# A change to a kernel

A Trainium2 kernel in Tile. Each change is traced through the code before it is run; then its result is given, and at the end why.

## The inputs

From the reference program:

~~~python
D_MODEL = 1024
BATCH = 1
SEQ = 256
DEPTH = 1
GRID_W = 64
CTX_LEN = 256
MLA_HEADS = 8
MLA_NOPE = 64
MLA_ROPE = 32
MLA_QK = MLA_NOPE + MLA_ROPE
MLA_V = 64
Q_LORA = 384
KV_LORA = 256
NA_HEADS = 8
NA_DIM = 64
NA_WIN_H = 8
NA_WIN_W = 16
MIX_WIDTH = MLA_HEADS * MLA_V + NA_HEADS * NA_DIM
Q_COLS = Q_LORA + NA_HEADS * NA_DIM
KV_COLS = KV_LORA + MLA_ROPE + 2 * NA_HEADS * NA_DIM
N_GROUPS = 4
EXPERTS_PER_GROUP = 4
N_EXPERTS = N_GROUPS * EXPERTS_PER_GROUP
TOP_K_IN_GROUP = 2
D_EXPERT = 512
Q_BLOCK = 128
ROPE_THETA = 10000.0
NORM_EPS = 1e-6
MASK_VALUE = -1e30
CHUNK = 64
D_MIX = D_MODEL
HEAD_DIM = 64
N_HEADS_A = 8
N_HEADS_B = 8
D_A = N_HEADS_A * HEAD_DIM
D_B = N_HEADS_B * HEAD_DIM
SG_BLOCK = 128
D_FF = 2816
CONV_W = 3
EPS = 1e-6
D_IN = 2 * D_A + 3 * D_B + N_HEADS_B
_drawn_inputs = setup_inputs
def setup_inputs(seed=0):
    out = dict(first_inputs(seed))
    for name, value in second_inputs(seed + 1).items():
        if name != "x":
            out[name + "_2"] = value
    return out
def setup_inputs(seed=0):
    import zlib
    import numpy as np
    out = dict(_drawn_inputs(seed))
    spreads = {}
    factors = {'b_mod': 2.728,
     'norm_attn_g': 8.0,
     'norm_ffn_g': 4.956,
     'q_a_norm_g': 8.0,
     'kv_a_norm_g': 8.0,
     'na_rel_bias': 4.467,
     'b_router_group': 8.0,
     'b_router_expert': 8.0,
     'norm_mix_g_2': 3.508,
     'sg_ln_g_2': 7.938,
     'norm_ffn_g_2': 11.191,
     'b_conv_2': 22.955,
     'norm_final_g_2': 21.554,
     'sg_b_2': 3.254}
    for name, (base, spread) in spreads.items():
        noise = np.random.default_rng([zlib.crc32(name.encode()), seed]).standard_normal(out[name].shape)
        drawn = base * np.exp(spread * noise) if base else spread * noise
        out[name] = __import__('jax').numpy.asarray(drawn.astype(out[name].dtype))
    for name, factor in factors.items():
        out[name] = (out[name] * factor).astype(out[name].dtype)
    return out
~~~

## The kernel

This version passes the check below. Parts that the changes do not touch are left out, as marked.

~~~python
import math
from contextlib import ExitStack
import numpy as np
import concourse.bass as bass
import concourse.tile as tile
from concourse import mybir
F32 = mybir.dt.float32
F32R = mybir.dt.float32r
I32 = mybir.dt.int32
AF = mybir.ActivationFunctionType
OP = mybir.AluOpType
AX = mybir.AxisListType
PSUM = bass.MemoryType.PSUM
P = 128
D = 1024
KD = 8
T = 256
# ... lines 18 to 20 left out
CAP = 64
# ... lines 22 to 24 left out
class Cols:
    def __init__(self):
        self.at, self.parts, self.n = {}, [], 0
    def add(self, name, a):
        a = np.asarray(a)
        if a.shape[0] < P:
            a = np.concatenate([a, np.zeros((P - a.shape[0],) + a.shape[1:], a.dtype)])
        a = a.reshape(P, -1)
        self.at[name] = (self.n, self.n + a.shape[1])
        self.parts.append(a)
        self.n += a.shape[1]
    def array(self):
        return np.ascontiguousarray(np.concatenate(self.parts, axis=1))
def _consts():
    c, ca, cz = Cols(), Cols(), Cols()
    f = np.float32
    c.add("ident", np.eye(P, dtype=f))
    t = np.arange(P)
    c.add("sel", (t[:, None] % 32 == np.arange(2)[None, :]).astype(f))
    c.add("before", (t[:, None] < t[None, :]).astype(f))
    s = np.arange(T)
    cz.add("upto0", (t[:, None] <= s[None, :]).astype(f))
    cz.add("upto1", (t[:, None] + P <= s[None, :]).astype(f))
    cz.add("causal", np.where(t[None, :] <= t[:, None], 0.0, NEG).astype(f))
    cz.add("pick", -(t[:, None] % 32 == np.arange(8)[None, :]).astype(f))
    q = np.arange(P) % 64
    k = np.arange(64)
    st = np.clip(q - 8, 0, 48)
    ok = (k[None, :] >= st[:, None]) & (k[None, :] < st[:, None] + 16)
    ca.add("win", np.where(ok, 0.0, NEG).astype(f))
    half = 16
    inv = (f(10000.0) ** (-np.arange(0, half, 2, dtype=f) / f(half))).astype(f)
    pos = np.arange(T)
    ang = np.concatenate([(pos // 64).astype(f)[:, None] * inv, (pos % 64).astype(f)[:, None] * inv], axis=1)
    cos, sin = np.cos(ang).astype(f), np.sin(ang).astype(f)
# ... lines 60 to 66 stand in the diff
    v = np.asarray(v).reshape(-1, P)
    return v.T
def _mmaj(w):
    k, m = w.shape[0] // P, w.shape[1] // P
    a = w.reshape(k, P, m, P).transpose(2, 1, 0, 3).reshape(m, P, k * P)
# ... lines 72 to 77 left out
def _pad(a):
    return np.concatenate([a, np.zeros((P, 2048 - a.shape[1]), a.dtype)], axis=1)[None]
# ... lines 80 to 91 left out
PRE_LAG = 2
DECAY_AT = ['', '', 't', 'c', '', 'd0', 'd4', '']
WARM_Z = 8
NORM_AT = (0, 2)
ATTEND = ['d2 s0 g1 g0 s1', 'd6 g2 g3', 's2', 's3', '', '', '', '']
# ... lines 97 to 103 stand in the diff
         "B6 C5 B7 A7 C6 C7")
MANUAL = {mybir.EngineType.PE}
WPB = 2
RAW = 4
BIG = 13
def layout(i):
    g = {k: np.asarray(v) for k, v in i.items()}
# ... lines 111 to 116 stand in the diff
    v.add("b_mod", _col(g["b_mod"][0]))
    for n in ("norm_attn_g", "q_a_norm_g", "norm_ffn_g", "kv_a_norm_g", "norm_mix_g_2", "norm_ffn_g_2"):
        v.add(n, _col(g[n][0]))
    v.add("final_norm_g", _col(g["final_norm_g"]))
# ... lines 121 to 124 left out
    br = np.concatenate([g["b_router_group"][0], g["b_router_expert"][0]])
    v.add("b_router", np.broadcast_to(br, (P, 20)))
# ... lines 127 to 129 left out
    out["vec"] = v.array()
    VEC_AT.update(v.at)
    out["xT"] = np.ascontiguousarray(g["x"][0].T.reshape(KD, P, T).transpose(1, 0, 2))
    out["cT"] = np.ascontiguousarray(g["ctx"][0].T.reshape(KD, P, T).transpose(1, 0, 2))
# ... lines 134 to 136 left out
    out["wmod"] = np.ascontiguousarray(np.concatenate([m1, m23], axis=0))
# ... lines 138 to 145 left out
        _pad(np.concatenate([q2, kr2], axis=1)),
# ... lines 147 to 155 left out
    out["wA"] = np.ascontiguousarray(np.concatenate(wa, axis=0))
    rb = np.pad(g["na_rel_bias"][0][:, 4:11].transpose(1, 0, 2), ((0, 0), (0, 0), (48, BW - 48 - 31)))
    out["relb"] = np.tile(rb.reshape(1, -1), (64, 1))
    we = np.empty((NE, 6, P, 2048), np.float32)
# ... lines 160 to 162 left out
    out["wE"] = we
# ... lines 164 to 174 left out
    ]
    out["wC"] = np.ascontiguousarray(np.concatenate(wc, axis=0))
    out["sgw"] = np.ascontiguousarray(g["sg_w_2"][0].transpose(2, 0, 1))
    out["sgb"] = np.ascontiguousarray(g["sg_b_2"][0])
# ... lines 179 to 185 stand in the diff
    mm = nc.tensor.matmul
    dbg = dbg or {}
    def dump(name, ap):
        if name in dbg:
            nc.sync.dma_start(dbg[name], ap)
    with ExitStack() as top:
        def pool(st, name, bufs=1, side="left", **kw):
            return st.enter_context(tc.tile_pool(name=name, bufs=bufs, side=side, reuse_waits="tile", **kw))
        cp = pool(top, "cp")
        pool(top, "gapW").tile([P, 16], F32, name="gapW")
        wp = pool(top, "wp", bufs=WPB)
        pool(top, "gapH").tile([P, 16], F32, name="gapH")
        ho = pool(top, "ho")
        rawp = pool(top, "rawp", bufs=RAW, side="right")
        psp = top.enter_context(tc.tile_pool(name="psp", bufs=8, space=PSUM))
        top.enter_context(tc.manual_schedule(engines=MANUAL))
        X = cp.tile([P, KD, T], F32, name="X")
        V = cp.tile([P, vec.shape[1]], F32, name="V")
        C = cp.tile([P, consts.shape[1]], F32, name="C")
        vcut, ccut = vat["norm_attn_g"][1], cat["sel"][1]
        nc.sync.dma_start(V[:, :vcut], vec[:, :vcut])
        nc.sync.dma_start(X, xT)
        nc.gpsimd.dma_start(C[:, :ccut], consts[:, :ccut])
# ... lines 209 to 211 left out
        def warm(func, after_):
            follow(nc.scalar.activation(junk, eps, func), after_)
# ... lines 214 to 220 left out
        def cst(name):
            a, b = cat[name]
            return C[:, a:b]
        ident = cst("ident")
# ... lines 225 to 233 left out
        after = [None]
        hold = []
        def follow(d, e):
            tc.add_manual_dep(d.ins, e.ins.name, order_only, reason="first things first")
# ... lines 238 to 242 left out
        def pieces(n, cuts):
            return [(n * i // cuts, n * (i + 1) // cuts) for i in range(cuts)]
        def load(src, n=2048, pl=None, cuts=1):
            t = (pl or rawp).tile([P, 2048], F32, name=nm_("raw"), tag="raw")
            for a, b in pieces(n, cuts):
                queue(nc.sync.dma_start(t[:, a:b], src[:, a:b]))
            return t
        splitpools = [wp]
        turn = [0]
        def split(src, n=2048, pl=None):
            return halves(load(src, n, pl), n)
        def halves(raw, n=2048, slots=None, step=1024, on=None):
            out = []
            for a in range(0, n, step):
                b = min(a + step, n)
                if slots is None:
                    pl = splitpools[turn[0] % len(splitpools)]
                    turn[0] += 1
                    hl = pl.tile([P, 2048], F32R, name=nm_("w"), tag="w")
                else:
                    hl = slots.tile([P, 2048], F32R, name=nm_("whl"), tag="raw")
                h, l = hl[:, :1024], hl[:, 1024:]
                hc = nc.scalar.copy(h[:, : b - a], raw[:, a:b])
                after[0] = (on or nc.vector).tensor_sub(l[:, : b - a], raw[:, a:b], h[:, : b - a])
                if hold:
# ... lines 268 to 270 left out
                    follow(hc, g[0])
                    follow(after[0], g[1])
                out.append((h, l))
            return out
        def pairhl(name):
            return (ho.tile([P, KD, T], F32R, name=name + "H", tag="tH"), ho.tile([P, KD, T], F32R, name=name + "L", tag="tL"))
# ... lines 277 to 281 left out
        def moe_chunk(i):
            p, r = divmod(i, 12)
            return wE[2 * p + r % 2, r // 2]
        def square_sum(acc_, m, src, pl, tag):
            if m == 0:
                nc.scalar.activation(acc_, src, AF.Square)
            else:
                sq = pl.tile([P, acc_.shape[-1]], F32, name=nm_("sq"), tag=tag)
                return nc.scalar.activation(sq, src, AF.Square), nc.vector.tensor_add(acc_, acc_, sq)
        def rstd_cols(sums, n, col):
# ... lines 292 to 295 left out
            return nc.scalar.activation(col, pc[:, :nb], AF.Sqrt, bias=eps, scale=1.0 / n), nc.vector.reciprocal(col, col)
        def spread(col):
            nb = col.shape[-1]
            pb = bank()
            for b in range(nb):
                mm(pb[:, b * P:(b + 1) * P], col[:, b:b + 1].to_broadcast([P, P]), ident, start=True, stop=True)
            return pb
        sr = ExitStack()
        with ExitStack() as sa:
            ap = pool(sa, "ap")
            big = pool(sr, "big", bufs=BIG, side="right")
            def bigt(shape, name, dt=F32):
                n = int(np.prod(shape[1:]))
                t = big.tile([P, 2048], dt, name=name, tag="raw")
                t = t[:shape[0], :n]
                if len(shape) == 3:
                    return t.rearrange("p (a b) -> p a b", a=shape[1])
                if len(shape) == 4:
                    return t.rearrange("p (a b c) -> p a b c", a=shape[1], b=shape[2])
                return t
# ... lines 316 to 349 left out
            with ExitStack() as sp:
# ... lines 351 to 376 left out
                col = pp.tile([P, 4], F32, name="colA")
# ... lines 378 to 397 left out
                def gemv(c):
                    raw = mraw[c] if c in mraw else load(wmod[c])
# ... lines 400 to 422 left out
                def ready_w(group):
                    c = {"A": 0, "B": 3, "C": 4}[group]
                    raw = wraw[c] if c in wraw else load(wA[c])
# ... lines 426 to 548 left out
            lexp = [None]
# ... lines 550 to 553 left out
                pt = ar.tile([P, 512], F32, name=nm_("P"), tag="P", bufs=LEAD + 1)
# ... lines 555 to 558 left out
            class Unit:
# ... lines 560 to 579 left out
                def turn(self):
                    pt = bank()
                    for kb in range(4):
                        nc.tensor.transpose(pt[:, kb * P:(kb + 1) * P], self.p[:, kb * P:(kb + 1) * P], ident)
                    self.pS = ar.tile([P, 512], F32, name=nm_("pS"), tag="pS", bufs=4)
                    nc.scalar.copy(self.pS, pt)
            def values(ua, ub):
                pair, b, na = ua.pair, ua.b, ua.na
                tb = slice(b * P, (b + 1) * P)
# ... lines 589 to 597 left out
            def attend(na, fills, every, extra):
# ... lines 599 to 604 left out
                for i, u in enumerate(us):
# ... lines 606 to 627 left out
            def ukv_v(b):
                ps = bank()
                tb = slice(b * P, (b + 1) * P)
# ... lines 631 to 635 left out
            def uq(g):
                ws_ = halves(load(wA[10 + g], 1152), 1152, step=768)
                for b in range(2):
                    pqs[b, g] = bank()
                    tb = slice(b * P, (b + 1) * P)
# ... lines 641 to 646 left out
            def uq_rope(b, g):
                cb = cs[:, b:b + 1].to_broadcast([P, 4, 16])
                sb_ = sn[:, b:b + 1].to_broadcast([P, 4, 16])
                qt = ar.tile([P, 4, 96], F32, name=nm_("qt"), tag="qt", bufs=2)
# ... lines 651 to 653 left out
                for lo, ca, cb_, op in ((64, cb, sb_, OP.subtract), (80, sb_, cb, OP.add)):
                    ta = ar.tile([P, 4, 16], F32, name=nm_("ta"), tag="ta", bufs=1)
                    tb_ = ar.tile([P, 4, 16], F32, name=nm_("tb"), tag="tb", bufs=1)
# ... lines 657 to 661 left out
            def uq_turn(b, g):
                pt = bank()
                for j in range(4):
                    nc.tensor.transpose(pt[:96, j * P:(j + 1) * P], qts[b, g][:, j], ident)
                gates.append(nc.scalar.activation(QM[:, 4 * g:4 * g + 4, b * P:(b + 1) * P], pt[:96].rearrange("p (j t) -> p j t", j=4), AF.Copy,
                                                  scale=96 ** -0.5))
            ukv = []
            def fill(what):
                for w in what.split():
# ... lines 671 to 677 left out
                    else:
                        if not ukv:
                            ukv.extend(split(wA[9]))
# ... lines 681 to 694 left out
            bigB = [None]
# ... lines 696 to 698 left out
            def moe_next():
                i = moe_q[0]
                moe_q[0] += 1
                n = i - len(KIND)
# ... lines 703 to 709 stand in the diff
                    tc.add_manual_dep(d.ins, (used[n] if n >= 0 else moe_gate[0]).ins.name, complete, reason="prefetch")
                return t
            w_raw = {c: load(wA[c]) for c in (12, 13)}
            w_raw.update({c: load(wA[c]) for c in (14, 15)})
            ws = {}
            def w_out_tile(c0, ks, m, then=None):
# ... lines 716 to 719 left out
                for i, k in enumerate(ks):
                    s = slice((m % 2) * 512 + i * P, (m % 2) * 512 + (i + 1) * P)
                    mm3(ps[:, :T], (h[:, s], l[:, s]), (oH[:, k], oL[:, k]), i == 0, i == 3)
                nc.vector.scalar_tensor_tensor(X[:, m], ps[:, :T], mod2[:, m:m + 1], X[:, m], op0=OP.mult, op1=OP.add)
# ... lines 724 to 734 left out
        sb = ExitStack()
        bp = pool(sb, "bp")
        br = pool(sb, "br", bufs=2)
        bigB.append(pool(sb, "bigB", bufs=3))
# ... lines 739 to 744 stand in the diff
        ws[14], ws[15] = halves(w_raw[14]), halves(w_raw[15], slots=bigB[-1])
        wr = vv("w_router").rearrange("p (k n) -> p k n", n=20)
        wrG = sgt[:, 0:160].rearrange("p (k n) -> p k n", n=20)
        nc.vector.tensor_mul(wrG, wr, G2.unsqueeze(2).to_broadcast([P, KD, 20]))
        wrS = sgt[:, 160:320].rearrange("p (k n) -> p k n", n=20)
        nc.vector.tensor_mul(wrS, wr, mod2[:, 8:16].unsqueeze(2).to_broadcast([P, KD, 20]))
# ... lines 751 to 753 left out
        tks = {}
        acc2 = mix[:, 0:T]
        sqs = [mix[:, T:2 * T], mix[:, 2 * T:3 * T]]
# ... lines 757 to 778 left out
        for g in range(2):
            for b in range(2):
                tks[g, b] = bank()
                for k in range(4):
                    nc.tensor.transpose(tks[g, b][:, k * P:(k + 1) * P], X[:, 4 * g + k, b * P:(b + 1) * P], ident)
        ready.extend(moe_next() for _ in range(len(KIND) - moe_q[0]))
        dump("x1", X)
        with sb:
            def small(shape, name, dt=F32):
                return bp.tile([P] + shape, dt, name=name)
            def bc(ap_, n):
                return ap_.unsqueeze(len(ap_.shape)).to_broadcast(list(ap_.shape) + [n])
            col = small([2], "colB")
            for b in range(2):
                sq_ = nc.scalar.activation(col[:, b:b + 1], lgs[b][:, 32:33], AF.Sqrt, bias=eps, scale=1.0 / D)
            warm(AF.Exp, sq_)
            nc.vector.reciprocal(col, col)
            L, ex = [sgt[:, o:o + 40].rearrange("p (b g j) -> p b g j", b=2, j=4) for o in (320, 360)]
            for b in range(2):
                nc.vector.scalar_tensor_tensor(L[:, b].rearrange("p g j -> p (g j)"), lgs[b][:, 0:20], col[:, b:b + 1], lg0, op0=OP.mult, op1=OP.add)
            gF = vv("final_norm_g")
            nc.vector.tensor_mul(gFM, gF, vv("norm_mix_g_2"))
            prio = cst("prio").rearrange("p (b g j) -> p b g j", b=2, j=4)
            mx_ = small([2, 5], "mx_")
# ... lines 803 to 812 stand in the diff
            oh = small([2, 5, 4], "oh")
            nc.vector.tensor_tensor(oh, e1, bc(mx_, 4), op=OP.is_equal)
            d2 = small([2, 5, 4], "d2")
            nc.vector.scalar_tensor_tensor(d2, oh, NEG, L, op0=OP.mult, op1=OP.add)
            mx2 = small([2, 5], "mx2")
            nc.vector.tensor_reduce(mx2, d2, axis=AX.X, op=OP.max)
            nc.vector.tensor_tensor(e1, d2, bc(mx2, 4), op=OP.is_equal)
            nc.vector.tensor_mul(e1, e1, prio)
            nc.vector.tensor_reduce(mx2, e1, axis=AX.X, op=OP.max)
            nc.vector.tensor_tensor(e1, e1, bc(mx2, 4), op=OP.is_equal)
# ... lines 823 to 825 left out
            sel = small([2, 4, 4], "sel")
            nc.vector.tensor_mul(sel, top, bc(goh, 4))
            self_ = sel.rearrange("p b g j -> p (b g j)")
            sel = sel.rearrange("p b g j -> p b (g j)")
            rk = bank()
            mm(rk[:, 0:32], cst("before"), self_, start=True, stop=False)
            mm(rk[:, 16:32], ones, sel[:, 0], start=False, stop=True)
            place = small([2, 16], "place")
            nc.vector.scalar_tensor_tensor(place, sel, -1000.0, rk[:, 0:32].rearrange("p (b n) -> p b n", b=2), op0=OP.mult, op1=OP.add)
# ... lines 835 to 847 stand in the diff
            nc.vector.tensor_reduce(den[:, :, 0:1], ex[:, :, 0:1], axis=AX.X, op=OP.add)
            nc.vector.reciprocal(den, den)
            cw = small([2, 4], "cw")
# ... lines 851 to 857 stand in the diff
                mm(rk2[:, 0:16], ones, sel[:, 1], start=False, stop=True)
                most = small([1], "most")
# ... lines 860 to 866 stand in the diff
                    nc.tensor.transpose(ot[:16, b * P:(b + 1) * P], over[:, b], ident)
                nc.vector.tensor_copy(ovT, ot[:16, :T])
                nc.gpsimd.dma_start(ovD, ovT)
                dump("comb", comb)
            mosti = small([1], "mosti", I32)
            ovD = tc.dram_tile([16, T], F32, name="ovD")
            pend = None
            def combine(yH, yL, ST, then=None):
                for m in range(KD):
# ... lines 876 to 878 left out
                    mm(o, yH[:, m * P:(m + 1) * P], ST, start=True, stop=False)
                    mm(o, yL[:, m * P:(m + 1) * P], ST, start=False, stop=True)
                    if m % 2 == 1:
                        for mi in (m - 1, m):
                            e = nc.vector.scalar_tensor_tensor(X[:, mi], ps[:, (mi % 2) * T:(mi % 2 + 1) * T], mod2[:, 24 + mi:25 + mi], X[:, mi],
                                                               op0=OP.mult, op1=OP.add)
# ... lines 885 to 893 left out
            YY = bigt([P, 2, D], "YY", F32R)
            yH, yL = YY[:, 0], YY[:, 1]
            def affine(dst, src, k, on_vector):
                if on_vector:
                    nc.vector.tensor_scalar(dst, src, G2[:, k:k + 1], mod2[:, 8 + k:9 + k], op0=OP.mult, op1=OP.add)
                else:
                    nc.scalar.activation(dst, src, AF.Identity, scale=G2[:, k:k + 1], bias=mod2[:, 8 + k:9 + k])
# ... lines 901 to 910 stand in the diff
            for p in range(8):
                def pairmm(ps, c0):
                    for hf in range(2):
                        wa, wb = next_pair()
                        for kk in range(4):
                            k = 4 * hf + kk
                            s = slice(kk * 512, (kk + 1) * 512)
                            la = mm(ps[0:64], XE[:, k, 0:64], wa[:, s], start=k == 0, stop=k == KD - 1)
                            lb = mm(ps[64:128], XE[:, k, 64:128], wb[:, s], start=k == 0, stop=k == KD - 1)
                        freed(la, lb)
                if p == 1:
                    late_routing()
                pg = bank()
# ... lines 924 to 943 stand in the diff
                for hf in range(2):
                    o = slice(hf * 256, hf * 256 + 256)
                    nc.vector.scalar_tensor_tensor(sg[:, o], sg[:, o], wt, pu[:, o], op0=OP.mult, op1=OP.mult)
                for hf in range(2):
                    o = slice(hf * 256, hf * 256 + 256)
                    pt = bank()[:, :256]
                    for i in range(2):
                        nc.tensor.transpose(pt[:, i * P:(i + 1) * P], hd[:, 2 * hf + i], ident)
                    nc.scalar.copy(sg[:, o], pt)
                if p < 7:
                    slots_of(p + 1)
                    gather(p + 1)
                pd = [bank(), bank()]
                for hf in range(2):
                    wa, wb = next_pair()
                    for ff in range(2):
                        f = 2 * hf + ff
                        for n in range(2):
                            s = slice(ff * D + n * 512, ff * D + (n + 1) * 512)
# ... lines 963 to 965 left out
                for n in range(2):
                    o = slice(n * 512, (n + 1) * 512)
                    ylast = (nc.scalar.copy(yH[:, o], pd[n]), nc.vector.tensor_sub(yL[:, o], pd[n], yH[:, o]))
                pend = (yH, yL, ST)
                if p == 2:
# ... lines 971 to 983 stand in the diff
                        with tc.For_i(0, NE, 1) as e:
                            nc.gpsimd.dma_start(cr, ovD[bass.ds(e, 1)].to_broadcast([P, T]))
                            def dload(c):
                                t = fw[c % 2]
                                nc.sync.dma_start(t, wE[bass.ds(e, 1), c].rearrange("o p n -> p (o n)"))
                                return t
                            wg = [dload(0), dload(1)]
                            for f in range(4):
                                pg = bank()
                                for k in range(KD):
                                    s = slice((k % 4) * 512 + f * P, (k % 4) * 512 + (f + 1) * P)
# ... lines 995 to 997 left out
                            for f in range(4):
                                pu = bank()
                                for k in range(KD):
                                    s = slice((k % 4) * 512 + f * P, (k % 4) * 512 + (f + 1) * P)
# ... lines 1002 to 1005 left out
                            for m in range(KD):
                                ps = bank()
                                for f in range(4):
                                    s = slice((f % 2) * D + m * P, (f % 2) * D + (m + 1) * P)
                                    mm(ps[:, :T], wd[f // 2][:, s], hid[:, f], start=f == 0, stop=f == 3)
# ... lines 1011 to 1017 stand in the diff
                pre.append((hl[:, :1024], hl[:, 1024:]))
                return nc.scalar.copy(pre[i][0], raw0[:, i * 1024:(i + 1) * 1024])
            def pre_low(i, on):
                return on.tensor_sub(pre[i][1], raw0[:, i * 1024:(i + 1) * 1024], pre[i][0])
            def operands(k, e):
                if k in PRE_AT:
                    follow(pre_high(PRE_AT.index(k)), hlast[0])
                follow(e, hlast[1])
                hlast[0] = nc.scalar.activation(hH[:, k], X[:, k], AF.Copy, scale=gFM[:, k:k + 1])
# ... lines 1027 to 1031 left out
            for i, on in enumerate((nc.vector, nc.gpsimd)):
                low = pre_low(i, on)
                if i == 0:
                    follow(low, hlast[1])
                    hlast[1] = low
            for k in range(KD):
                if k in ON_POOL:
                    xg = sqs[ON_POOL.index(k) % 2]
                    nc.gpsimd.tensor_mul(xg, X[:, k], gFM[:, k:k + 1].to_broadcast([P, T]))
                    nc.gpsimd.tensor_sub(hL[:, k], xg, hH[:, k])
                else:
                    d = nc.vector.scalar_tensor_tensor(hL[:, k], X[:, k], gFM[:, k:k + 1], hH[:, k], op0=OP.mult, op1=OP.subtract)
                    follow(d, hlast[1])
# ... lines 1045 to 1049 left out
        with ExitStack() as sc:
            rawC = pool(sc, "rawC", bufs=2, side="right")
            wpC = pool(sc, "wpC", bufs=2, side="right")
            splitpools[:] = [wpC, wpC, wp, wp]
# ... lines 1054 to 1056 left out
            cr = pool(mst, "cr1", bufs=2)
            seq = [rawp, rawp, rawC, rawp, rawp, rawC]
            wq = [0]
            def csplit(i):
# ... lines 1061 to 1063 left out
                return split(wC[i], pl=seq[wq[0] % 6])
            def proj2_pair(wa, wb, lag):
                ps = [bank(), bank()]
                for _, i, k in sorted([(k, 0, k) for k in range(KD)] + [(k + lag, 1, k) for k in range(KD)]):
                    h, l = (wa, wb)[i]
                    s = slice(k * P, (k + 1) * P)
# ... lines 1070 to 1077 left out
            def proj2(hl):
                ps = bank()
                h, l = hl
                for k in range(KD):
                    s = slice(k * P, (k + 1) * P)
                    mm3(ps[:, :T], (h[:, s], l[:, s]), (hH[:, k], hL[:, k]), k == 0, k == KD - 1)
                return ps
            def tokproj(c0, meanwhile={}):
                pw = [bank(), bank()]
                for c in range(2):
                    ch = csplit(c0 + c)
                    for kk in range(4):
                        k = 4 * c + kk
                        h, l = ch[kk // 2]
                        s = slice((kk % 2) * 512, (kk % 2 + 1) * 512)
                        for b in range(2):
                            tb = slice(b * P, (b + 1) * P)
# ... lines 1095 to 1099 left out
            nc.gpsimd.dma_start(lnr, sgln[0:1].to_broadcast([P, 512]))
            sbr = mx.tile([P, 4, P], F32, name="sbr")
            sbv = sgb.rearrange("(j two) t -> two j t", two=2)
            for r in range(2):
                nc.gpsimd.dma_start(sbr[64 * r:64 * r + 64], sbv[r:r + 1].to_broadcast([64, 4, P]))
            sw = mx.tile([P, 8, P], F32, name="sw")
            nc.gpsimd.dma_start(sw, sgw)
            nc.gpsimd.memset(sw[64:128, :, 0:64], 0.0)
            CZ = mx.tile([P, constsZ.shape[1]], F32, name="CZ")
            nc.gpsimd.dma_start(CZ, constsZ)
# ... lines 1110 to 1120 left out
            def squares(k):
                sq = acc2 if k == 0 else dec.rearrange("p a b -> p (a b)")[:, (k % 6) * 512:(k % 6 + 1) * 512].rearrange("p (a b) -> p a b", a=2)
                nc.scalar.activation(sq[:, 0], X[:, k], AF.Square)
                nc.scalar.activation(sq[:, 1], X[:, k], AF.Square, scale=gF[:, k:k + 1])
# ... lines 1125 to 1133 left out
            for k in range(KD):
                s = slice(k * 8, (k + 1) * 8)
# ... lines 1136 to 1140 left out
            def norms():
# ... lines 1142 to 1145 left out
                nc.vector.tensor_scalar(r1c, pc[:, 0:2], 1.0 / D, EPS, op0=OP.mult, op1=OP.add)
# ... lines 1147 to 1208 left out
            def gate_tok(pw):
                for b in range(2):
                    nc.scalar.activation(va[:, b * 8:(b + 1) * 8].rearrange("p g d -> p (g d)"), pw[b], AF.Gelu,
                                         scale=rzc[:, b:b + 1])
                st = mx.tile([P, 16], F32, name="st")
# ... lines 1214 to 1301 left out
            for b in range(2):
                nc.scalar.activation(vb[:, b], pw[b], AF.Copy, scale=rzc[:, b:b + 1])
            wt = csplit(10) + csplit(11)
            pss = [bank() for _ in range(4)]
            def w_out_part(i, part):
                h, l = wt[i]
                for k in range(4 * part, 4 * part + 4):
                    s = slice(k * P, (k + 1) * P)
# ... lines 1310 to 1315 left out
            for k in range(KD):
                nc.vector.scalar_tensor_tensor(X[:, k], X[:, k], gF[:, k:k + 1], r1, op0=OP.mult, op1=OP.mult)
# ... lines 1318 to 1321 left out
            for c in range(0, 4, 2):
                if c:
                    wt = csplit(10 + c) + csplit(11 + c)
                    pss = [bank() for _ in range(4)]
                for i in range(4):
# ... lines 1327 to 1331 left out
                    flast = (nc.scalar.activation(fH[:, m], X[:, m], AF.Copy, scale=gN[:, m:m + 1]),
                             nc.vector.scalar_tensor_tensor(fL[:, m], X[:, m], gN[:, m:m + 1], fH[:, m], op0=OP.mult, op1=OP.subtract))
# ... lines 1334 to 1339 left out
            for k in range(KD):
                for b in range(2):
                    mm(yo[b][k // 4][:, (k % 4) * P:(k % 4 + 1) * P], X[:, k, b * P:(b + 1) * P], ident, start=k % 4 == 0, stop=False)
# ... lines 1343 to 1345 left out
            sq_ = nc.scalar.activation(colD, pc[:, 0:2], AF.Sqrt, bias=eps, scale=1.0 / D)
# ... lines 1347 to 1350 left out
            cr = pool(sc, "cr2", bufs=2)
            pool(sc, "gapD").tile([P, 16], F32, name="gapD")
            wpD = pool(sc, "wpD", bufs=4)
            hH, hL = fH, fL
            rD = cc.tile([P, T], F32, name="rD")
            gfr = cc.tile([P, D], F32, name="gfr")
            nc.gpsimd.dma_start(gfr, gfin[0:1].to_broadcast([P, D]))
            wcv = vv("w_conv").rearrange("p (j n) -> p j n", j=3)
            bcv = vv("b_conv")
            def ff_up(i):
# ... lines 1361 to 1366 left out
                for v, ps in enumerate(pss):
                    n = i + NF * v
                    a = cr.tile([P, T], F32, name=f"a{i}{v}", tag="a", bufs=6)
                    t = cr.tile([P, T], F32, name=f"t{i}{v}", tag="t", bufs=4)
                    nc.vector.tensor_mul(t, ps[:, :T], rD)
                    nc.scalar.activation(a, t, AF.Identity, bias=bcv[:, n:n + 1], scale=wcv[:, 2, n:n + 1])
                    nc.vector.scalar_tensor_tensor(a[:, 1:], t[:, 0:T - 1], wcv[:, 1, n:n + 1], a[:, 1:], op0=OP.mult, op1=OP.add)
                    nc.vector.scalar_tensor_tensor(a[:, 2:], t[:, 0:T - 2], wcv[:, 0, n:n + 1], a[:, 2:], op0=OP.mult, op1=OP.add)
# ... lines 1375 to 1379 left out
                mH = cr.tile([P, T], F32R, name=f"mH{i}", tag="mH", bufs=3)
                mL = cr.tile([P, T], F32R, name=f"mL{i}", tag="mL", bufs=3)
# ... lines 1382 to 1384 left out
            def ff_down(i, m):
# ... lines 1386 to 1388 left out
                for b in range(2):
                    tb = slice(b * P, (b + 1) * P)
                    for n in range(2):
                        s = slice(n * 512, (n + 1) * 512)
# ... lines 1393 to 1406 left out
            for b in range(2):
                s2 = cr.tile([P, 2], F32, name=f"s2{b}", tag="s2")
                sm = cr.tile([P, 1], F32, name=f"sm{b}", tag="sm")
                yt = cr.tile([P, D], F32, name=f"yt{b}", tag="yt")
                for n in range(2):
                    o = slice(n * 512, (n + 1) * 512)
                    sq = cr.tile([P, 512], F32, name=f"fsq{b}{n}", tag="fsq")
                    d = nc.scalar.activation(sq, yo[b][n], AF.Square, accum_out=s2[:, n:n + 1])
                    if b:
                        follow(d, root)
                    scaled = nc.vector.tensor_mul(yt[:, o], yo[b][n], gfr[:, o])
                follow(scaled, nc.vector.tensor_add(sm, s2[:, 0:1], s2[:, 1:2]))
                root = nc.scalar.activation(sm, sm, AF.Sqrt, bias=eps, scale=1.0 / D)
                nc.vector.reciprocal(sm, sm)
                nc.vector.tensor_scalar(yt[:, 0:512], yt[:, 0:512], sm, None, op0=OP.mult)
                nc.sync.dma_start(out[b * P:(b + 1) * P, 0:512], yt[:, 0:512])
# ... lines 1423 to 1429 stand in the diff
    arrays = layout(inputs)
    nc = _bacc.Bacc("TRN2", target_bir_lowering=False, num_devices=1)
    args, feed = {}, {}
    for name in _INS:
        feed[f"in_{name}"] = arrays[name]
        args[name] = nc.dram_tensor(f"in_{name}", arrays[name].shape, F32, kind="ExternalInput").ap()
    args["out"] = nc.dram_tensor("out_0", (T, D), F32, kind="ExternalOutput").ap()
    with tile.TileContext(nc, **TCARGS) as tc:
        build(tc, **args)
    r = _run(nc, [feed], core_ids=[0])
    return r.results[0]["out_0"].reshape(1, T, D)
~~~

## The check

Each version is built for the chip and then run in the instruction-level simulator with its race detector on. The run must end, and the outputs must be finite and agree with the reference within bounds. A version can fail by a data race, a semaphore race, a deadlock, NaN or inf, wrong values, a read of memory that it has not written, or a refusal by the build. The simulator fills memory that was never written with NaN and refuses most reads of bytes that still belong to an earlier tile. Tile gives a tile its slot at its first write; tiles of one tag take their slots in the order in which the code first writes them, while other ready work may be reordered; a deadlock over slots is found when the kernel is built.

## Change 1, to the kernel above

~~~diff
--- before.py
+++ after.py
@@ -60,7 +60,8 @@
     ca.add("cos", cos.reshape(2, P, 16).transpose(1, 0, 2))
     ca.add("sin", sin.reshape(2, P, 16).transpose(1, 0, 2))
     ca.add("ropeT", np.concatenate([cos.T, cos.T, -sin.T, sin.T], axis=0))
-    c.add("slot", np.broadcast_to(np.arange(CAP, dtype=f) - f(1000.0), (P, CAP)))
+    c.add("slot", np.broadcast_to(np.where(np.arange(CAP)<24, np.arange(CAP, dtype=f) - f(1000.0), f(-5000.0)), (P, CAP)))
+    c.add("tok", 1.0 + t[:, None] + P * np.arange(2, dtype=f)[None, :])
     c.add("prio", np.broadcast_to(np.array([4, 3, 2, 1], f), (P, 10, 4)))
     return c, ca, cz
 def _col(v):
@@ -97,7 +98,7 @@
 LAG = 2
 DELAY_FROM = NF - 2
 LASTCUT = 94
-KIND = [1] * 9 + [0, 0, 1, 0, 0, 2, 2, 2, 3, 3, 4, 1]
+KIND = [1] * 9 + [0, 0, 1, 0, 0, 2, 2, 2, 3, 3, 1]
 FIRST = "m0 w0 m1 w3"
 WARM = 5
 EARLY = ("pA g0 r0 s0 c0 h0 g1 c1 h1 A0 g2 A1 c2 h2 pB g3 B0 B1 c3 h3 A2 B2 pC g4 C0 C1 B3 c4 g5 h4 A3 C2 A4 c5 h5 B4 C3 g6 A5 c6 g7 h6 B5 C4 l0 A6 c7 h7 "
@@ -111,6 +112,7 @@
     out = {}
     for n, c in zip(("consts", "constsA", "constsZ"), _consts()):
         out[n] = c.array()
+    out["tokr"] = np.ascontiguousarray(np.broadcast_to(1.0 + np.arange(T, dtype=np.float32), (P, T)))
     v = Cols()
     cc = np.stack([g["c"][0], g["c_ctx"]], axis=-1)
     v.add("cond", cc.reshape(KD, P, 2).transpose(1, 0, 2))
@@ -179,7 +181,7 @@
     out["sgln"] = np.ascontiguousarray(g["sg_ln_g_2"][0].reshape(1, 512))
     out["gfin"] = np.ascontiguousarray(g["norm_final_g_2"].reshape(1, D))
     return out
-def build(tc, xT, cT, consts, constsA, constsZ, vec, wmod, wA, relb, wE, wC, sgw, sgb, sgln, gfin, out, dbg=None):
+def build(tc, xT, cT, consts, constsA, constsZ, tokr, vec, wmod, wA, relb, wE, wC, sgw, sgb, sgln, gfin, out, dbg=None):
     nc = tc.nc
     vat = VEC_AT
     cat, catA, catZ = [c.at for c in _consts()]
@@ -703,7 +705,7 @@
                 kind = KIND[i % len(KIND)]
                 if kind == 0:
                     return load(moe_chunk(i), cuts=2 if i >= LASTCUT else 1)
-                pl, tag = {1: (big, "raw"), 2: (bigB[-1], "raw"), 3: (wp, "w"), 4: (ho, "tL")}[kind]
+                pl, tag = {1: (big, "raw"), 2: (bigB[-1], "raw"), 3: (wp, "w")}[kind]
                 t = pl.tile([P, 2048], F32, name=nm_("raw"), tag=tag)
                 for a, b in pieces(2048, 2 if i >= LASTCUT else 1):
                     d = queue(nc.sync.dma_start(t[:, a:b], moe_chunk(i)[:, a:b]))
@@ -739,6 +741,8 @@
         mix = bigt([P, 2048], "mix")
         XE = mix[:, :KD * P].rearrange("p (k s) -> p k s", k=KD)
         sgt = mix[:, 1024:1536]
+        tokrow = mix[:, 1792:2048]
+        nc.gpsimd.dma_start(tokrow, tokr)
         warm(AF.Sqrt, lexp[0])
         G2 = bp.tile([P, KD], F32, name="G2")
         nc.vector.scalar_tensor_tensor(G2, mod2[:, 16:24], 1.0, vv("norm_ffn_g"), op0=OP.add, op1=OP.mult)
@@ -803,10 +807,11 @@
             nc.vector.tensor_reduce(mx_, L, axis=AX.X, op=OP.max)
             nc.vector.tensor_sub(L, L, bc(mx_, 4))
             lexp[0] = nc.scalar.activation(ex, L, AF.Exp)
-            hT = ho.tile([P, 2, D], F32, name="hT", tag="tH")
+            hTH = ho.tile([P, 2, D], F32R, name="hTH", tag="tH")
+            hTL = ho.tile([P, 2, D], F32R, name="hTL", tag="tL")
             for g in range(2):
                 for b in range(2):
-                    follow(nc.scalar.activation(hT[:, b, g * 512:(g + 1) * 512], tks[g, b], AF.Copy, scale=col[:, b:b + 1]), lexp[0])
+                    follow(nc.scalar.activation(hTH[:, b, g * 512:(g + 1) * 512], tks[g, b], AF.Copy, scale=col[:, b:b + 1]), lexp[0])
             e1 = small([2, 5, 4], "e1")
             nc.vector.scalar_tensor_tensor(e1, L, 0.0, prio, op0=OP.is_ge, op1=OP.mult)
             nc.vector.tensor_reduce(mx_, e1, axis=AX.X, op=OP.max)
@@ -835,13 +840,22 @@
             slot = cst("slot")
             SS = {}
             def slots_of(p):
-                SS[p] = mix[:, 1536 + p % 2 * 256:1792 + p % 2 * 256].rearrange("p (b e s) -> p b e s", b=2, e=2)
+                st = br.tile([P, 256], F32R, name=f"SS{p}", tag="SS", bufs=1)
+                SS[p] = st.bitcast(F32).rearrange("p (b s) -> p b s", b=2), st.rearrange("p (b s) -> p b s", b=2)
                 for b in range(2):
-                    nc.vector.tensor_tensor(SS[p][:, b], bc(place[:, b, 2 * p:2 * p + 2], CAP),
-                                            slot.unsqueeze(1).to_broadcast([P, 2, CAP]), op=OP.is_equal)
-                SS[p] = SS[p].rearrange("p b e s -> p b (e s)")
-            slots_of(0)
-            comb = small([2, 4, 4], "comb")
+                    d = nc.vector.tensor_tensor(SS[p][1][:, b].rearrange("p (e s) -> p e s", e=2), bc(place[:, b, 2 * p:2 * p + 2], CAP),
+                                                slot.unsqueeze(1).to_broadcast([P, 2, CAP]), op=OP.is_equal)
+                return d
+            placed = slots_of(0)
+            for g in range(2):
+                for b in range(2):
+                    o = slice(g * 512, (g + 1) * 512)
+                    placed_ = nc.vector.scalar_tensor_tensor(hTL[:, b, o], tks[g, b], col[:, b:b + 1], hTH[:, b, o], op0=OP.mult, op1=OP.subtract)
+                    follow(placed_, placed)
+                    placed = placed_
+            cb = small([2, 17], "cb")
+            nc.gpsimd.tensor_copy(cb[:, :, 16:17], cst("tok").unsqueeze(2))
+            comb = cb[:, :, 0:16].rearrange("p b (g j) -> p b g j", j=4)
             nc.vector.tensor_mul(comb, exe, top)
             den = small([2, 5], "den")
             nc.vector.tensor_reduce(den[:, :, 1:5], comb, axis=AX.X, op=OP.add)
@@ -851,7 +865,7 @@
             nc.vector.tensor_mul(cw, den[:, :, 1:5], goh)
             nc.vector.tensor_mul(cw, cw, den[:, :, 0:1].to_broadcast([P, 2, 4]))
             nc.vector.tensor_mul(comb, comb, bc(cw, 4))
-            comb = comb.rearrange("p b g j -> p b (g j)")
+            comb = cb[:, :, 0:16]
             def late_routing():
                 rk2 = bank()
                 mm(rk2[:, 0:16], ones, sel[:, 0], start=True, stop=False)
@@ -860,7 +874,7 @@
                 nc.vector.tensor_reduce(most, rk2[:, 0:16], axis=AX.X, op=OP.max)
                 nc.vector.tensor_copy(mosti, most)
                 over = d2.rearrange("p b g j -> p (b g j)")[:, :32].rearrange("p (b n) -> p b n", b=2)
-                nc.vector.scalar_tensor_tensor(over, place, float(CAP) - 1000.0, comb, op0=OP.is_ge, op1=OP.mult)
+                nc.vector.scalar_tensor_tensor(over, place, 24.0 - 1000.0, comb, op0=OP.is_ge, op1=OP.mult)
                 ovT = sgt[:16, :T]
                 ot = bank()
                 for b in range(2):
@@ -901,10 +915,11 @@
             def gather(p):
                 for g in range(2):
                     ps = bank()
-                    for k in range(4):
-                        for b in range(2):
-                            d = (4 * g + k) * P
-                            mm(ps[:, k * P:(k + 1) * P], hT[:, b, d:d + P], SS[p][:, b], start=b == 0, stop=b == 1)
+                    for i, ht in enumerate((hTH, hTL)):
+                        for k in range(4):
+                            for b in range(2):
+                                d = (4 * g + k) * P
+                                mm(ps[:, k * P:(k + 1) * P], ht[:, b, d:d + P], SS[p][1][:, b], start=i + k + b == 0, stop=i + k + b == 5)
                     for k in range(4):
                         affine(XE[:, 4 * g + k], ps[:, k * P:(k + 1) * P], 4 * g + k, k % 2)
             gather(0)
@@ -924,20 +939,20 @@
                 pairmm(pg, 0)
                 aux = bank()
                 for b in range(2):
-                    nc.tensor.transpose(aux[:, b * P:(b + 1) * P], SS[p][:, b], ident)
-                for b in range(2):
-                    mm(aux[:, 256:272], SS[p][:, b], comb[:, b], start=b == 0, stop=b == 1)
-                ST = br.tile([P, T], F32R, name=f"ST{p}", tag="ST")
-                nc.vector.tensor_copy(ST, aux[:, :T])
-                wt = br.tile([P, 1], F32, name=f"wt{p}", tag="wt")
-                nc.vector.tensor_copy(wt[0:64], aux[0:64, 256 + 2 * p:257 + 2 * p])
-                nc.vector.tensor_copy(wt[64:128], aux[64:128, 257 + 2 * p:258 + 2 * p])
+                    mm(aux[:, 0:17], SS[p][0][:, b], cb[:, b], start=b == 0, stop=b == 1)
+                wt = br.tile([P, 2], F32, name=f"wt{p}", tag="wt")
+                nc.vector.tensor_copy(wt[0:64, 0:1], aux[0:64, 2 * p:2 * p + 1])
+                nc.vector.tensor_copy(wt[64:128, 0:1], aux[64:128, 2 * p + 1:2 * p + 2])
+                nc.vector.tensor_copy(wt[:, 1:2], aux[:, 16:17])
+                tokc, wt = wt[:, 1:2], wt[:, 0:1]
                 pu = bank()
                 if p == 7:
                     combine(*pend)
                 pairmm(pu, 2)
                 if 0 < p < 7:
                     combine(*pend)
+                ST = br.tile([P, T], F32R, name=f"ST{p}", tag="ST", bufs=1)
+                nc.vector.tensor_scalar(ST, tokrow, tokc, None, op0=OP.is_equal)
                 sg = sgt
                 nc.scalar.activation(sg, pg, AF.Silu)
                 hd = sgt.rearrange("p (f t) -> p f t", f=4)
@@ -971,13 +986,15 @@
                     n_most = nc.values_load(mosti[0:1, 0:1], min_val=0, max_val=T)
                 if p == 6:
                     last[0] = None
-                    with tc.If(n_most > CAP):
-                        spare = [bigB[-1].tile([P, 2048], F32, name=f"spare{c}", tag="raw") for c in range(3)]
+                    with tc.If(n_most > 24):
+                        spare = [bigt([P, 2048], f"spare{c}") for c in range(3)]
                         H2f, fw = spare[0].rearrange("p (k t) -> p k t", k=KD), spare[1:]
+                        hR = fw[0].rearrange("p (b d) -> p b d", b=2)
+                        nc.vector.tensor_add(hR, hTH, hTL)
                         for k in range(KD):
                             ps = bank()
                             for b in range(2):
-                                nc.tensor.transpose(ps[:, b * P:(b + 1) * P], hT[:, b, k * P:(k + 1) * P], ident)
+                                nc.tensor.transpose(ps[:, b * P:(b + 1) * P], hR[:, b, k * P:(k + 1) * P], ident)
                             affine(H2f[:, k], ps[:, :T], k, False)
                         hc = bigt([P, 5, T], "hc")
                         hid, cr = hc[:, 0:4], hc[:, 4]
@@ -1011,7 +1028,7 @@
                                 nc.vector.scalar_tensor_tensor(X[:, m], ps[:, :T], mod2[:, 24 + m:25 + m], X[:, m], op0=OP.mult, op1=OP.add)
             hH, hL = pairhl("z")
             pre = []
-            raw0 = load(wC[0], cuts=2)
+            raw0 = load(wC[0], pl=big, cuts=2)
             hlast = list(ylast)
             def pre_high(i):
                 hl = wp.tile([P, 2048], F32R, name=nm_("w"), tag="w")
@@ -1423,7 +1440,7 @@
                 nc.scalar.activation(yt[:, 512:], yt[:, 512:], AF.Copy, scale=sm)
                 nc.sync.dma_start(out[b * P:(b + 1) * P, 512:], yt[:, 512:])
 TCARGS = dict(schedule_with_timeline_sim=True)
-_INS = ["xT", "cT", "consts", "constsA", "constsZ", "vec", "wmod", "wA", "relb", "wE", "wC", "sgw", "sgb", "sgln", "gfin"]
+_INS = ["xT", "cT", "consts", "constsA", "constsZ", "tokr", "vec", "wmod", "wA", "relb", "wE", "wC", "sgw", "sgb", "sgln", "gfin"]
 def kernel(**inputs):
     import concourse.bacc as _bacc
     from concourse.bass_utils import run_bass_kernel_spmd as _run
~~~

### Trace

**1. Hunks in order.**
- `slot`: real values for 24 columns, -5000 for the other 40. New constant `tok` [P,2].
- `KIND`: 21 entries become 20; the `4` (`ho`, tag `tL`) is gone.
- New input `tokr` [P,256], with the signature and `_INS` extended.
- `moe_next` loses kind 4.
- `tokrow = mix[:, 1792:2048]` is filled by a gpsimd DMA.
- `hT` is replaced by `hTH` (`tH`) and `hTL` (`tL`), both F32R.
- `SS` moves from `mix` into a `br` tile, tag `SS`, bufs=1. `cb` [P,2,17] carries `comb` plus the token number.
- `over` uses threshold 24-1000.
- `gather` becomes 16 matmuls per bank under one start flag.
- `aux` holds 17 columns; `ST` is now built on VectorE with bufs=1.
- The `If` threshold is 24; `spare` is taken from `big`; `hR` is new; `raw0` is loaded into `big`.

**2. Does the routing still cover every token?** `place` is `-1000*sel + rank`, so a chosen token holds rank-1000 and an unchosen one holds its rank, at least 0. Rank 0 matches column 0 and rank 23 matches column 23 (-977). Rank 24 gives -976, and columns 24 to 63 hold -5000, so nothing matches. `over` tests `place >= 24.0 - 1000.0`, that is -976, which catches rank 24 and up. Unchosen entries pass the test but are multiplied by a zero `comb`, since `top` and `goh` zero it. The two sets meet without gap or overlap. 256 tokens with two experts each over 16 experts average 32, so `n_most > 24` always holds and the fallback always runs.

**3. Do the `gather` flags suit one bank?** `start=i + k + b == 0` is true only at (0,0,0). That clears the written bits of the bank over all four quadrants, as M is 128. (0,0,1) accumulates on columns 0 to 127. (0,1,0) finds clear bits in columns 128 to 255 and overwrites; (0,3,0) does the same in the last block. Every i=1 matmul then adds. `stop` is true only at 1+3+1=5, the last one issued. The Trainium skill's PSUM page allows exactly this: `first_mm` only on the first matmul issued there, with disjoint columns. Both operands are F32R.

**4. Is `hTL` sound?** It computes `tks*col - hTH`, with one PSUM input, a [P,1] scalar, one SBUF input, and an SBUF output. `hTH` is written from the same `tks` before the subtraction in code order, so the dependency is tracked. `tks` keeps four banks until after `placed`. Between stands `rk = bank()`; the `lgs` banks are last read in the printed lines when `L` is formed, so eight slots leave room for `rk`. `placed` depends on `place`, then `rk`, then `sel`, none of which depends on `hTL`. The follow chain therefore has no cycle, and the `gather(0)` banks come after `rk` on the PE.

**5. Is `tL` free for `hTL`?** The only prefetch user of `tL` was kind 4, removed together with its KIND entry. The earlier pair `oH, oL` is read by `w_out_tile`, traced before. `pairhl("z")` comes after the last reader of `hTL`, which is `gather(7)` or the `If` body. The order is tH, tL each time.

**6. Slots of `big`, BIG=13.** Kind 1 occurs 9+1+1=11 times among 20; with `mix` and `YY` that is 13. At the end of p=6, chunks 0 to 83 are consumed and 84 to 95 remain. Modulo 20 they run from 4 to 15: positions 4 to 8 and 11 are kind 1, which is six slots. Six, `mix` and `YY` make eight, leaving five. The `If` takes `spare` x3 and `hc`, four in all, and `raw0` later takes one. In `bigB`, positions 14 and 15 hold two of three slots, so three spares would no longer fit there, and the move is consistent with that. `rawp` positions 9, 10, 12, 13 occupy all four slots, which explains `raw0` in `big`. Middle trip: chunk 40 waits on `used[20]`, so at most eleven kind-1 chunks are in flight.

**7. Reuse with bufs=1.** `SS[p]` is read by `gather(p)` and by `aux` in trip p. `slots_of(p + 1)` follows both in code. `ST` of p-1 is read by `combine(*pend)` in trip p. At p=1 and p=6 that call precedes the new `ST`; at p=7 the `if p == 7` call does too. Trip 0 has no `pend`. So the write after read is always forward in program order, and the slot can be released.

**8. Values of `ST`.** `aux[:, 16]` sums `SS*tok`: one term t+1 for a filled slot, 0 for an empty one. `tokrow` runs 1 to 256, so 0 matches nothing. The matmul is F32 with small integers through the `bitcast(F32)` view, so equality is exact. The weight columns are 2p and 2p+1 of 17; at p=7 they are 14 and 15, short of column 16. The `tensor_scalar` takes an F32 [P,1] pointer, which is legal.

**9. Who writes `tokrow` and `tok`, and who overwrites them?** The DMA writes all 256 columns of `tokrow` at allocation. Printed users of `mix` are `acc2` and `sqs` (0 to 767), `XE` (0 to 1023) and `sgt` (1024 to 1535). `SS` no longer touches 1536 upward. Lines 757 to 778 are left out, so other scratch there is not visible. `tok` sits behind `ccut`; the load of the rest of `C` is among unprinted lines, which already serve `before`, `slot` and `prio`.

**10. Dtype of `tok`.** `1.0 + t[:, None]` is float64, so the concatenated `consts` becomes float64 on the host, while the DRAM tensor is F32. Whether the runner converts or refuses is not printed, and the Trainium skill does not say. An element-wise assignment would convert exactly. This stays a risk, not a finding.

**11. Fallback body.** `hR` is [P,2,1024] in `fw[0]`, exactly 2048 columns. `tensor_add(hR, hTH, hTL)` restores F32. The transposes read `hR` before `dload(0)` overwrites `fw[0]`, a tracked write after read. `mosti` is written in trip 1 and loaded in trip 2. `ovD` is written by `late_routing` before the loop reads it. `hc` needs 1280 of 2048 columns.

**12. Space and shapes.** `br` gains one 1 KiB `SS` and loses one 1 KiB `ST`; `cb` and `wt` grow by bytes. `cb[:, :, 0:16]` splits into (g j) within a row and is used unmerged as [P,2,16]. `cst("tok").unsqueeze(2)` is [P,2,1], matching its target, and GpSimd touches only SBUF there.

**13. Weighing.** No printed line leads to a failure. The remaining risks are the float64 constant array, unseen scratch in `mix` above 1792, and the fallback now always taken. The riskiest new access is the shared-bank accumulation in `gather`, closed by `start=i + k + b == 0`, which is met once per bank. The forecast is a pass.

Verdict before the run: it passes the check (chance of passing: 76 in 100).

### Result

The version passed the check.

## Why change 1 passed

A near version deadlocked:

~~~text
DeadlockException: Deadlock detected!
Tile raw603_4020 (needed by I-4021, InstDMACopy from kernel.py::250) is waiting for a slot of tag 'raw' of pool 'rawp' (bufs=4); all of that tag's slots are held by raw548_3549, raw549_3559, raw552_3576, raw553_3578.
Tile spare1_3727 (needed by I-3725, BassTileConditionalBlock from kernel.py::989) is waiting for a slot of tag 'raw' of pool 'bigB' (bufs=3); only 2 of that tag's slots are held (by raw554_3588, raw555_3591), but this control-flow block can't start until as many are free as its body uses.
If the tiles on a line above must be live at the same time, raise bufs= for their tag or give some of them another tag.
[cut]
~~~

From that version to this one (the hunks that bear on the fault; 5 others are left out):

~~~diff
--- before.py
+++ after.py
@@ -987,6 +987,6 @@
                 if p == 6:
                     last[0] = None
-                    with tc.If(n_most > CAP):
-                        spare = [bigB[-1].tile([P, 2048], F32, name=f"spare{c}", tag="raw") for c in range(3)]
+                    with tc.If(n_most > 24):
+                        spare = [bigt([P, 2048], f"spare{c}") for c in range(3)]
                         H2f, fw = spare[0].rearrange("p (k t) -> p k t", k=KD), spare[1:]
                         hR = fw[0].rearrange("p (b d) -> p b d", b=2)
@@ -1029,5 +1029,5 @@
             hH, hL = pairhl("z")
             pre = []
-            raw0 = load(wC[0], cuts=2)
+            raw0 = load(wC[0], pl=big, cuts=2)
             hlast = list(ylast)
             def pre_high(i):
~~~

The easiest place to break was slot supply around the `tc.If` in trip `p == 6`. At that point chunks 84 to 95 are prefetched for trip 7. With a 20-entry `KIND` they sit at positions 4 to 15, and positions 14 and 15 are kind 2: two of the three `bigB` slots. Trip 7's matmuls release them, and those stand behind the block in the manually ordered PE stream.

The near version took `bigB[-1].tile(...)` for `range(3)`. The message states the deciding rule: the block "can't start until as many are free as its body uses", with `raw554` and `raw555` held. Three needed, one free, so a cycle.

`spare = [bigt([P, 2048], f"spare{c}") for c in range(3)]` prevents it. In `big`, six chunks plus `mix` and `YY` make 8 of 13; three spares and `hc` make 12.

The old `spare` lines stand in the passing kernel too. There `KIND` had 21 entries, so chunks 84 to 95 fell on positions 0 to 11, none of kind 2.

The `raw603` line, likely `raw0`, shows `rawp` full; positions 9, 10, 12 and 13 are kind 0. It is likely a consequence, as trip 7 frees those slots. `pl=big` removes that wait; either edit alone was not run.

On a chip. No chip run of this version is shown, and a pass in the simulator leaves that open.

The trace in hindsight. The forecast was right. Step 6 decided it: twelve remaining chunks, positions 4 to 15, six of kind 1, 6 + 2 + 4 = 12 of 13, two of three `bigB` slots held; the near version's message confirms the last count.

Step 10's float64 `consts` doubt is settled for the simulator run only. Steps 4, 5 and 9 lean on left-out lines: the `lgs` banks, the `oH, oL` readers and scratch in `mix`. The pass shows no clash there under the check. Step 2's claim that the fallback always runs holds: 256 × 2 / 16 = 32, so the maximum exceeds 24.

To carry over. When the length of a prefetch cycle such as `KIND` changes, recount which pool slots the outstanding chunks hold at each control-flow block, and compare the free slots with everything that block's body allocates at once.
